# A change to a kernel

A Trainium2 kernel in raw Bass. Each change is traced through the code before it is run; then its result is given, and at the end why.

## The inputs

From the reference program:

~~~python
D_MODEL = 1024
BATCH = 1
SEQ = 512
DEPTH = 2
N_MIXERS = 2
N_RET_LAYERS = (DEPTH + 1) // 2
N_DIFF_LAYERS = DEPTH // 2
RMS_EPS = 1e-6
RET_HEADS = 4
RET_DK = D_MODEL // RET_HEADS
RET_DV = 2 * RET_DK
RET_CHUNK = 128
ROPE_BASE = 10000.0
RET_IN = 2 * RET_HEADS * RET_DK + 2 * RET_HEADS * RET_DV
DIFF_HEADS = 8
DIFF_DH = D_MODEL // (2 * DIFF_HEADS)
DIFF_DV = 2 * DIFF_DH
DIFF_IN = 4 * DIFF_HEADS * DIFF_DH + DIFF_HEADS * DIFF_DV
Q_BLOCK = 128
NEG_BIG = -1e30
REL_BUCKETS = 32
REL_MAX_EXACT = REL_BUCKETS // 2
REL_MAX_DIST = 128
D_FF = -(-8 * D_MODEL // (3 * 256)) * 256
kernel_name = "hybrid_retention_diffattn_sandwich"
_drawn_inputs = setup_inputs
def setup_inputs(seed: int = 0) -> dict:
    key = jax.random.key(seed)
    ks = jax.random.split(key, 12)
    f32 = jnp.float32
    nrm = jax.random.normal
    return {
        "x": nrm(ks[0], (BATCH, SEQ, D_MODEL), f32),
        "norm_gains": 1.0 + 0.05 * nrm(ks[1], (DEPTH, 4, D_MODEL), f32),
        "ret_w_in": nrm(ks[2], (N_RET_LAYERS, D_MODEL, RET_IN), f32) * D_MODEL ** -0.5,
        "ret_w_out": nrm(ks[3], (N_RET_LAYERS, RET_HEADS * RET_DV, D_MODEL), f32)
                     * (RET_HEADS * RET_DV) ** -0.5,
        "diff_w_in": nrm(ks[4], (N_DIFF_LAYERS, D_MODEL, DIFF_IN), f32) * D_MODEL ** -0.5,
        "diff_w_out": nrm(ks[5], (N_DIFF_LAYERS, DIFF_HEADS * DIFF_DV, D_MODEL), f32)
                      * (DIFF_HEADS * DIFF_DV) ** -0.5,
        "diff_lambda": 0.1 * nrm(ks[6], (N_DIFF_LAYERS, 4, DIFF_DH), f32),
        "diff_subln": 1.0 + 0.05 * nrm(ks[7], (N_DIFF_LAYERS, DIFF_DV), f32),
        "rel_bias_table": 0.5 * nrm(ks[8], (REL_BUCKETS, DIFF_HEADS), f32),
        "ffn_w_gate": nrm(ks[9], (DEPTH, D_MODEL, D_FF), f32) * D_MODEL ** -0.5,
        "ffn_w_up": nrm(ks[10], (DEPTH, D_MODEL, D_FF), f32) * D_MODEL ** -0.5,
        "ffn_w_down": nrm(ks[11], (DEPTH, D_FF, D_MODEL), f32) * D_FF ** -0.5,
    }
def setup_inputs(seed=0):
    import zlib
    import numpy as np
    out = dict(_drawn_inputs(seed))
    spreads = {}
    factors = {}
    for name, (base, spread) in spreads.items():
        noise = np.random.default_rng([zlib.crc32(name.encode()), seed]).standard_normal(out[name].shape)
        drawn = base * np.exp(spread * noise) if base else spread * noise
        out[name] = __import__('jax').numpy.asarray(drawn.astype(out[name].dtype))
    for name, factor in factors.items():
        out[name] = (out[name] * factor).astype(out[name].dtype)
    return out
~~~

## The kernel

This version passes the check below. Parts that the changes do not touch are left out, as marked.

~~~python
from contextlib import ExitStack
import concourse.bass as bass
import numpy as np
from concourse import mybir
F32 = mybir.dt.float32
F32R = mybir.dt.float32r
BF16 = mybir.dt.bfloat16
ACT = mybir.ActivationFunctionType
ALU = mybir.AluOpType
AX_X = mybir.AxisListType.X
P = 128
S = 512
D = 1024
ST = S // P
KT = D // P
EPS = 1e-6
BANK = 512
RET_HEADS = 4
RET_DK = D // RET_HEADS
RET_DV = 2 * RET_DK
DIFF_HEADS = 8
DIFF_DH = D // (2 * DIFF_HEADS)
DIFF_DV = 2 * DIFF_DH
GROUP = 2
GROUPS = DIFF_HEADS // GROUP
# ... lines 26 to 30 left out
UNIT = 2048
HALF = UNIT // 2
PACKED = S + 384 + P + 256
RET_OFF = {3: 0, 2: 512, 0: 896, 1: 1024}
OFF = {1: 0, 3: 256, 2: 768, 0: 1152}
RET_N = 6
RETO_U = RET_N * RET_HEADS
RETO_N = RET_HEADS * RET_DV // (2 * P)
FFN_N = FT // 2
GU_U = [RETO_U + RETO_N, 0]
DN_U = [GU_U[0] + 2 * FFN_N, 0]
DIFF_U = DN_U[0] + FFN_N
DIFF_N = 4
DIFFO_U = DIFF_U + DIFF_N * GROUPS
DIFFO_N = KT // 2
GU_U[1] = DIFFO_U + DIFFO_N
DN_U[1] = GU_U[1] + 2 * FFN_N
CLOSERS = [(RETO_U, RETO_N), (DN_U[0], FFN_N), (DIFFO_U, DIFFO_N), (DN_U[1], FFN_N)]
CLOSER_BASE = [sum(n for _, n in CLOSERS[:c]) for c in range(4)]
PRIME = 2
def build(nc, A, out):
    bias_rows = nc.dram_tensor("bias_rows", (DIFF_HEADS, 640), F32, kind="Internal").ap()
    bias_tiles = nc.dram_tensor("bias_tiles", (DIFF_HEADS, P, S), F32, kind="Internal").ap()
    with ExitStack() as ctx:
# ... lines 55 to 62 left out
        w_hi = [sb(f"w_hi{i}", [P, UNIT], F32R) for i in range(2)]
# ... lines 64 to 74 left out
        rel = sb("rel", [BUCKETS + 1, DIFF_HEADS])
        stat = [sb(f"stat{j}", [P, 33]) for j in range(GROUP)]
# ... lines 77 to 89 left out
        with ExitStack() as ffn:
            hidden = sb("hidden", [P, FT, S], within=ffn)
            sil = sb("sil", [P, 2, S], within=ffn)
            spare_hi = sb("spare_hi", [P, UNIT], F32R, ffn)
            spare_lo = sb("spare_lo", [P, UNIT], F32R, ffn)
            act_hi = [sb(f"act_hi{i}", [P, 2, S], F32R, ffn) for i in range(3)]
            act_lo = [sb(f"act_lo{i}", [P, 2, S], F32R, ffn) for i in range(3)]
        with ExitStack() as diff:
            oT = sb("oT", [P, KT, S], within=diff)
            q_hi = sb("q_hi", [P, GROUP, S], F32R, diff)
            q_lo = sb("q_lo", [P, GROUP, S], F32R, diff)
            k_hi = sb("k_hi", [P, GROUP, S], F32R, diff)
            k_lo = sb("k_lo", [P, GROUP, S], F32R, diff)
            v_parts = sb("v_parts", [P, ST, GROUP, 2, DIFF_DV], F32R, diff)
            o_n = [sb(f"o_n{j}", [P, ST, P], within=diff) for j in range(GROUP)]
            nbias = [sb(f"nbias{j}", [P, S], within=diff) for j in range(GROUP)]
            sb("under_spare", [P, 2 * UNIT], within=diff)
# ... lines 107 to 112 stand in the diff
            return ps[:, b * BANK:(b + n) * BANK]
        def scores(t, i):
# ... lines 115 to 122 stand in the diff
        w_split = sem("w_split")
        w_used = sem("w_used")
        w_pool = sem("w_pool")
        a_hi_made = sem("a_hi_made")
        a_split = sem("a_split")
# ... lines 128 to 135 left out
        nbias_in = [sem(f"nbias_in{j}") for j in range(GROUP)]
# ... lines 137 to 185 left out
        v_hi_made = sem("v_hi_made")
        v_split = sem("v_split")
        qk_mm = sem("qk_mm")
        shared_bank = sem("shared_bank")
        inputs_seen = sem("inputs_seen")
        lg_made = sem("lg_made")
# ... lines 192 to 205 left out
        o_normed = sem("o_normed")
        o_turned = sem("o_turned")
        oT_made = sem("oT_made")
# ... lines 209 to 212 left out
        gate_w = [A["ffn_w_gate"][l].rearrange("(k p) n -> p k n", p=P) for l in range(2)]
        up_w = [A["ffn_w_up"][l].rearrange("(k p) n -> p k n", p=P) for l in range(2)]
        close_w = [w.rearrange("(k p) n -> p k n", p=P) for w in (
            A["ret_w_out"][0], A["ffn_w_down"][0], A["diff_w_out"][0], A["ffn_w_down"][1])]
# ... lines 217 to 226 stand in the diff
            return bass.AP(tensor=src.tensor, offset=src.offset, ap=[[0, P], [1, n]])
        def weight_parts(slot):
            return (w_hi[slot][:], w_lo[slot][:]) if slot < 2 else (spare_hi[:], spare_lo[:])
        def last_slots(c):
            a, b = (CLOSERS[c][0] + CLOSERS[c][1] - 1) % 2, (CLOSERS[c][0] + CLOSERS[c][1]) % 2
            return (b, 2, a, b) if c == 1 else (2, b, a, 2)
        def closing_steps(c, step, eng):
            n = CLOSERS[c][1]
# ... lines 235 to 244 left out
        def _(sp):
            def load(u, slot, src, free=True):
                if free:
                    sp.wait_ge(w_split, u - 1 + PRIME)
                k, n = src.shape[1], src.shape[2]
                dst = raw[slot][:, 0:k * n].rearrange("p (k n) -> p k n", k=k)
                sp.dma_start(dst, src).then_inc(raw_in[slot], 16)
            def decay_of(h):
                sp.dma_start(decay[:], A["decay"][:, bass.ds(h * PACKED, PACKED)]).then_inc(decay_in, 16)
            def ret_columns(first, h, n, j=None):
                tiles = slice(0, KT) if j is None else slice(4 * j, 4 * j + 4)
                return ret_in_w[:, tiles, bass.ds(h * n + first, n)]
# ... lines 257 to 272 left out
            sp.wait_ge(w_split, PRIME)
# ... lines 274 to 279 left out
            def closing(c):
                u0, n = CLOSERS[c]
                def step(i, par):
                    load(u0 + i, (u0 + par) % 2, close_w[c][:, bass.ds(2 * i, 2), :])
                load(u0, u0 % 2, close_w[c][:, 0:2, :])
                gain = A["norm_gains"][c // 2]
                sp.wait_ge(pre_scaled, ST * (c + 1))
                if c:
                    sp.wait_ge(post_scaled, ST * c)
                else:
                    sp.wait_ge(qk_split, 2 * RET_HEADS)
                sp.dma_start(g_post[:], spread(gain[2 * (c % 2) + 1], D)).then_inc(gpost_in, 16)
                if c < 3:
                    nxt = A["norm_gains"][(c + 1) // 2][2 * ((c + 1) % 2)]
                    sp.dma_start(g_pre[:], spread(nxt, D)).then_inc(gpre_in, 16)
                def but_first(i, par):
                    if not (isinstance(i, int) and i == 0):
                        step(i, par)
                closing_steps(c, but_first, sp)
                for i in range(n - 3, n):
                    step(i, i)
# ... lines 301 to 305 left out
            s0, s1 = DIFF_U % 2, (DIFF_U + 1) % 2
# ... lines 307 to 312 left out
            def bias_tile(head, j):
                src = bias_tiles[bass.ds(head, 1)].rearrange("a p s -> (a p) s")
                sp.dma_start(nbias[j][:], src).then_inc(nbias_in[j], 16)
# ... lines 316 to 323 left out
            with sp.Fori(0, GROUPS - 1) as g:
# ... lines 325 to 327 left out
                for j in range(GROUP):
                    sp.wait_ge(lg_made, 16 * g + 8 * j + 8)
# ... lines 330 to 339 left out
        def _(pool):
# ... lines 341 to 343 left out
            def rsqrt(mean_sq, ms_sem, ms_n, out_ap, done, cols):
                nc.gpsimd.tensor_tensor(out_ap, mean_sq, eps[:, 0:cols], ALU.add).then_inc(ms_sem, 1)
                pool.wait_ge(ms_sem, ms_n)
                nc.gpsimd.tensor_tensor(out_ap, out_ap, expo[:, 0:cols], ALU.pow).then_inc(done, 1)
# ... lines 348 to 353 left out
            def boundary(c):
                post(c, 0)
                post(c, 1)
                if c == 3:
                    post(c, 2)
                    post(c, 3)
                    return
                pre(c + 1, 0)
                pre(c + 1, 1)
                post(c, 2)
                u = CLOSERS[c][0] + CLOSERS[c][1] + 1
                high, low = weight_parts(last_slots(c)[3])
                pool.wait_ge(w_hi_made, u + 1)
                nc.gpsimd.tensor_tensor(low[:, 0:HALF], raw[u % 2][:, 0:HALF], high[:, 0:HALF].bitcast(F32),
                                        ALU.subtract).then_inc(w_pool, 1)
                pre(c + 1, 2)
                post(c, 3)
                pre(c + 1, 3)
# ... lines 372 to 395 left out
        def _(act):
# ... lines 397 to 401 left out
            def prep(u, slot, high=None, used=None, size=UNIT):
                act.wait_ge(w_used, (u - 1 if used is None else used) + PRIME)
                act.wait_ge(raw_in[slot], 8 * (u - slot) + 16)
                high = w_hi[slot][:] if high is None else high
                nc.scalar.activation(high, raw[slot][:, 0:size], ACT.Copy).then_inc(w_hi_made, 1)
            def mean_square(src, col, done, before):
# ... lines 408 to 412 left out
                nc.scalar.activation(junk[:, 0:n], src, ACT.Square, scale=n ** -0.5, accum_out=ssq[:, col:col + 1]).then_inc(done, 1)
# ... lines 414 to 422 left out
            def pre_high(c, t):
                act.wait_ge(pre_turned, ST * c + t + 1)
                nc.scalar.activation(h_hi[:, :, t * P:(t + 1) * P],
                                     turned_rows(c, t), ACT.Copy).then_inc(h_hi_made, 1)
            def post_square(c, t):
                if t < ST - 1:
                    act.wait_ge(row_done, (ST - 1) * c + t + 1)
                else:
                    act.wait_ge(w_used, CLOSERS[c][0] + CLOSERS[c][1] + PRIME)
# ... lines 432 to 434 left out
                mean_square(bank(2 * t, 2), t, post_ssq, before)
            def boundary(c):
                nxt = CLOSERS[c][0] + CLOSERS[c][1]
                if c == 3:
                    for t in range(ST):
                        post_square(c, t)
                    return
                slots = last_slots(c)
                post_square(c, 0)
                post_square(c, 1)
                pre_square(c + 1, 0)
                pre_square(c + 1, 1)
                prep(nxt, nxt % 2, weight_parts(slots[2])[0], used=nxt - 2)
                pre_high(c + 1, 0)
                post_square(c, 2)
                pre_high(c + 1, 1)
                prep(nxt + 1, (nxt + 1) % 2, weight_parts(slots[3])[0], used=nxt - 1)
                pre_square(c + 1, 2)
                post_square(c, 3)
                pre_square(c + 1, 3)
                pre_high(c + 1, 2)
# ... lines 456 to 462 stand in the diff
                    prep(u0 + i + 1, (u0 + par + 1) % 2)
                    a_high(c, i + 1, (u0 + par + 1) % 2)
                closing_steps(c, step, act)
                slots = last_slots(c)
                a_high(c, n - 2, 2)
                prep(u0 + n - 2, (u0 + n) % 2, weight_parts(slots[0])[0], used=u0 + n - 4 if slots[0] == 2 else None)
                prep(u0 + n - 1, (u0 + n - 1) % 2, weight_parts(slots[1])[0], used=u0 + n - 3)
                a_high(c, n - 1, (u0 + n) % 2)
                boundary(c)
            def gate_up(l):
                def step(i, first=False, last=False):
                    u = GU_U[l] + 2 * i
                    if first:
                        prep(u + 2, u % 2, used=u)
                    else:
                        prep(u + 1, (GU_U[l] + 1) % 2)
                    act.wait_ge(w_used, u + 1 + PRIME)
                    act.wait_ge(hid_made, 1 + FFN_N * l + i)
                    nc.scalar.activation(sil[:], bank(0, 2).rearrange("p (a s) -> p a s", a=2), ACT.Silu)\
                        .then_inc(sil_made, 1)
                    if not first:
                        prep(u + 2, GU_U[l] % 2)
                    if last:
                        a_high(2 * l + 1, 0, (u + 2) % 2)
                step(0, first=True)
                with act.Fori(1, FFN_N - 1) as i:
                    step(i)
                step(FFN_N - 1, last=True)
# ... lines 491 to 493 left out
            prep(0, 0)
# ... lines 495 to 503 left out
            act.dma_start(bias_rows, tmp[0:DIFF_HEADS, 1, 0:640]).then_inc(bias_stored, 16)
# ... lines 505 to 507 left out
            def ret_head(h, last=False):
                u = 1 + RET_N * h
                for j in range(2):
                    prep(u + 1 + j, j)
                    act.wait_ge(rot_made, 2 * h + 1 + j)
                    nc.scalar.activation(qk_hi[:, 2 * j:2 * j + 2, :], tmp[:, 0, :].rearrange("p (a s) -> p a s", a=2),
                                         ACT.Copy).then_inc(qk_hi_made, 1)
                prep(u + 3, 0)
                for t in range(ST):
                    if t < ST - 1:
                        act.wait_ge(rv_row, (ST - 1) * h + t + 1)
                    else:
                        act.wait_ge(w_used, u + 3 + PRIME)
                    nc.scalar.activation(rv_hi[:, t, :], bank(4 + t), ACT.Copy).then_inc(rv_hi_made, 1)
                prep(u + 4, 1)
                act.wait_ge(inner_made, h + 1)
                nc.scalar.activation(in_hi[:], tmp[:].rearrange("p a d -> p (a d)")[:, 0:PACKED],
                                     ACT.Copy).then_inc(inner_hi_made, 1)
                prep(u + 5, 0)
                for t in range(ST):
                    act.wait_ge(ret_mm, ST * h + t + 1)
                    mean_square(bank(t), 8 + t, ret_ssq, [(ret_ssq, ST * h + t)] if t else [])
                if last:
                    a_high(0, 0, RETO_U % 2)
                for t in range(ST):
                    if t < ST - 1:
                        act.wait_ge(gate_row, (ST - 1) * h + t + 1)
                    else:
                        act.wait_ge(w_used, u + 5 + PRIME)
                    nc.scalar.activation(gated[:, t, :], bank(4 + t), ACT.Silu).then_inc(gate_made, 1)
                if not last:
                    prep(u + 6, 1)
                for t in range(ST):
                    act.wait_ge(y_turned, ST * h + t + 1)
                    nc.scalar.activation(yT[:, bass.ds(4 * h, 4), t * P:(t + 1) * P],
                                         bank(t).rearrange("p (a s) -> p a s", a=4), ACT.Copy).then_inc(yT_made, 1)
            with act.Fori(0, RET_HEADS - 1) as h:
                ret_head(h)
            ret_head(RET_HEADS - 1, last=True)
            closing(0)
            gate_up(0)
            closing(1)
            def q_high(j, b):
# ... lines 551 to 558 stand in the diff
                    e = lg[j][:, i, OFF[t]:OFF[t] + (t + 1) * P]
                    nc.scalar.activation(e, e, ACT.Exp, bias=stat[j][:, 4 * i + t:4 * i + t + 1], scale=-1.0,
                                         accum_out=stat[j][:, 8 + 4 * i + t:9 + 4 * i + t]).then_inc(exp_made, 1)
            def aT_high(head):
                act.wait_ge(a_turned, head + 1)
                nc.scalar.activation(aT_hi[:], turned_maps, ACT.Copy).then_inc(aT_hi_made, 1)
# ... lines 565 to 567 left out
            def oT_copy(head, j, b):
                act.wait_ge(o_turned, head + 1)
                nc.scalar.activation(oT[:, bass.ds(head, 1), :].rearrange("p a s -> p (a s)"), bank(b), ACT.Copy,
                                     scale=subg[:, 1:2]).then_inc(oT_made, 1)
            s0, s1 = DIFF_U % 2, (DIFF_U + 1) % 2
            def prep_v(u, used):
                prep(u, s0, spare_hi[:, 0:HALF], used, HALF)
                prep(u + 1, s1, spare_hi[:, HALF:UNIT], used, HALF)
            act.wait_ge(w_used, DIFF_U + 1 + PRIME)
            for j in range(GROUP):
                q_high(j, j)
            prep_v(DIFF_U + 2, DIFF_U + 1)
            act.wait_ge(w_used, DIFF_U + 2 + PRIME)
            for j in range(GROUP):
                k_high(j, 2 + j)
            with act.Fori(0, GROUPS - 1) as g:
                u = DIFF_U + 2 + DIFF_N * g
                head = 2 * g
                prep(u + 2, s0, used=u)
                exps(head, 0)
                prep(u + 3, s1, used=u)
                act.wait_ge(v_half, g + 1)
                v_high(0)
                act.wait_ge(w_used, u + 2 + PRIME)
                v_high(1)
                exps(head + 1, 1)
# ... lines 594 to 596 left out
                act.wait_ge(w_used, u + 3 + PRIME)
# ... lines 598 to 600 left out
                prep_v(u + 4, u + 2)
                act.wait_ge(k_tile, g + 1)
                k_high(0, k_bank[0])
                o_square(head + 1, 1)
# ... lines 605 to 627 stand in the diff
        def _(dve):
            nc.vector.memset(rel[BUCKETS:BUCKETS + 1, :], MASKED).then_inc(set_up, 1)
            dve.sem_inc(w_split, PRIME)
            dve.sem_inc(w_used, PRIME)
            dve.sem_inc(hid_made, 1)
            dve.sem_inc(yT_made, ST)
            dve.sem_inc(oT_made, 1)
            def low(out_ap, whole, high, done):
                nc.vector.tensor_tensor(out_ap, whole, high.bitcast(F32), ALU.subtract).then_inc(done, 1)
            def prep(u, slot, place=None):
                high, rest = weight_parts(slot if place is None else place)
                dve.wait_ge(w_hi_made, u + 1)
                low(rest, raw[slot][:], high, w_split)
# ... lines 641 to 652 left out
            def pre_low(c, t):
                dve.wait_ge(h_hi_made, ST * c + t + 1)
                low(h_lo[:, :, t * P:(t + 1) * P], turned_rows(c, t),
                    h_hi[:, :, t * P:(t + 1) * P], h_split)
            def post_scale(c, t):
# ... lines 658 to 664 left out
                nc.vector.scalar_tensor_tensor(out=tmp[:, POST_PLACE[t], :], in0=bank(2 * t, 2),
# ... lines 666 to 671 left out
            def boundary(c):
                for t in range(2 if c < 3 else ST):
                    post_scale(c, t)
                    post_add(c, t)
                if c == 3:
                    return
                nxt = CLOSERS[c][0] + CLOSERS[c][1]
                slots = last_slots(c)
                pre_scale(c + 1, 0)
                pre_scale(c + 1, 1)
                prep(nxt, nxt % 2, slots[2])
                pre_low(c + 1, 0)
                post_scale(c, 2)
                pre_low(c + 1, 1)
                post_add(c, 2)
                dve.wait_ge(w_hi_made, nxt + 2)
                dve.wait_ge(w_pool, c + 1)
                high, rest = weight_parts(slots[3])
                low(rest[:, HALF:UNIT], raw[(nxt + 1) % 2][:, HALF:UNIT], high[:, HALF:UNIT], w_split)
                post_scale(c, 3)
                post_add(c, 3)
                pre_scale(c + 1, 2)
                pre_scale(c + 1, 3)
                pre_low(c + 1, 2)
                pre_low(c + 1, 3)
# ... lines 697 to 703 stand in the diff
                    prep(u0 + i + 1, (u0 + par + 1) % 2)
                    a_low(c, i + 1, (u0 + par + 1) % 2)
                closing_steps(c, step, dve)
                slots = last_slots(c)
                a_low(c, n - 2, 2)
                prep(u0 + n - 2, (u0 + n) % 2, slots[0])
                prep(u0 + n - 1, (u0 + n - 1) % 2, slots[1])
                a_low(c, n - 1, (u0 + n) % 2)
                boundary(c)
            def gate_up(l):
                def step(i, first=False, last=False):
                    u = GU_U[l] + 2 * i
                    if not first:
                        prep(u + 1, (GU_U[l] + 1) % 2)
                    prep(u + 2, GU_U[l] % 2)
                    if last:
                        a_low(2 * l + 1, 0, (u + 2) % 2)
                    dve.wait_ge(sil_made, FFN_N * l + i + 1)
                    dve.wait_ge(w_used, u + 2 + PRIME)
                    nc.vector.tensor_tensor(hidden[:, bass.ds(2 * i, 2), :], sil[:],
                                            bank(2, 2).rearrange("p (a s) -> p a s", a=2), ALU.mult)\
                        .then_inc(hid_made, 1)
                step(0, first=True)
                with dve.Fori(1, FFN_N - 1) as i:
                    step(i)
                step(FFN_N - 1, last=True)
# ... lines 730 to 732 left out
            prep(0, 0)
# ... lines 734 to 738 left out
            nc.vector.tensor_copy(tmp[0:DIFF_HEADS, 1, 0:640], ps[0:DIFF_HEADS, 6 * BANK:6 * BANK + 640]).then_inc(bias_cp, 1)
# ... lines 740 to 755 left out
            def ret_head(h, last=False):
# ... lines 757 to 759 left out
                for j in range(2):
                    prep(u + 1 + j, j)
                    dve.wait_ge(w_used, u + 1 + j + PRIME)
# ... lines 763 to 775 left out
                for t in range(ST):
                    dve.wait_ge(rv_hi_made, ST * h + t + 1)
                    low(rv_lo[:, t, :], bank(4 + t), rv_hi[:, t, :], rv_split)
                prep(u + 4, 1)
# ... lines 780 to 784 left out
                low(in_lo[:], inner, in_hi[:], inner_split)
                prep(u + 5, 0)
                if last:
                    a_low(0, 0, RETO_U % 2)
                dve.wait_ge(ret_rstd, h + 1)
                for t in range(ST):
                    dve.wait_ge(gate_made, ST * h + t + 1)
                    nc.vector.scalar_tensor_tensor(out=gated[:, t, :], in0=bank(t), scalar=rstd[:, 8 + t:9 + t],
                                                   in1=gated[:, t, :], op0=ALU.mult, op1=ALU.mult).then_inc(y_made, 1)
                if not last:
                    prep(u + 6, 1)
            with dve.Fori(0, RET_HEADS - 1) as h:
                ret_head(h)
            ret_head(RET_HEADS - 1, last=True)
            closing(0)
            gate_up(0)
            closing(1)
            def q_low(head, j, b):
                dve.wait_ge(q_hi_made, head + 1)
                nc.vector.scalar_tensor_tensor(out=q_lo[:, j, :], in0=bank(b), scalar=-(DIFF_DH ** -0.5),
                                               in1=q_hi[:, j, :].bitcast(F32), op0=ALU.mult,
                                               op1=ALU.subtract).then_inc(q_split, 1)
# ... lines 807 to 816 stand in the diff
                nc.vector.memset(stat[j][:, 32:33], 0.0).then_inc(inputs_seen, 1)
                dve.wait_ge(lam_made, 3)
                for n, (t, i) in enumerate(ORDER):
                    w = (t + 1) * P
                    nc.vector.tensor_tensor_reduce(out=lg[j][:, i, OFF[t]:OFF[t] + w], in0=scores(t, i),
                                                   in1=nbias[j][:, S - w:S], scale=1.0, scalar=3e38,
                                                   op0=ALU.add, op1=ALU.min,
                                                   accum_out=stat[j][:, 4 * i + t:4 * i + t + 1]).then_inc(lg_made, 1)
            def over_sums(head, j):
                st = stat[j]
                dve.wait_ge(inputs_seen, head + 1)
                dve.wait_ge(exp_made, 8 * head + 8)
                nc.vector.reciprocal(st[:, 16:24], st[:, 8:16]).then_inc(recip_made, 1)
                dve.wait_ge(recip_made, head + 1)
                nc.vector.tensor_scalar(st[:, 20:24], st[:, 20:24], lam[:, 5:6], None, ALU.mult).then_inc(lam_scaled, 1)
# ... lines 832 to 838 left out
            def aT_low(head):
                dve.wait_ge(aT_hi_made, head + 1)
                low(aT_lo[:], turned_maps, aT_hi[:], aT_split)
            def o_sum(head, j):
                dve.wait_ge(o_mm, head + 1)
                parts = bank(o_bank[j], 2).rearrange("p (t a d) -> p t d a", t=ST, a=2)
                nc.vector.tensor_reduce(o_n[j][:], parts, AX_X, ALU.add).then_inc(o_summed, 1)
            def o_norm(head, j):
# ... lines 847 to 850 left out
                nc.vector.tensor_tensor(o_n[j][:], o_n[j][:],
                                        st[:, 28:32].unsqueeze(2).to_broadcast([P, ST, P]), ALU.mult)\
                    .then_inc(o_normed, 1)
            s0, s1 = DIFF_U % 2, (DIFF_U + 1) % 2
# ... lines 855 to 861 left out
            for j in range(GROUP):
                k_low(j, j, 2 + j)
            with dve.Fori(0, GROUPS - 1) as g:
# ... lines 865 to 867 left out
                prep(u + 2, s0)
                over_sums(head, 0)
                prep(u + 3, s1)
                v_low(g, 0)
                attn(head, 0)
                v_low(g, 1)
                logits(head + 1, 1)
                q_low(head + 2, 0, q_bank[0])
                over_sums(head + 1, 1)
# ... lines 877 to 887 left out
            g, head = GROUPS - 1, DIFF_HEADS - GROUP
            logits(head, 0)
            prep(DIFFO_U, s0)
            over_sums(head, 0)
# ... lines 892 to 908 stand in the diff
        def _(pe):
            def three(out_ap, a_hi, a_lo, b_hi, b_lo, start, stop):
                nc.tensor.matmul(out_ap, a_hi, b_hi, start=start, stop=False)
                nc.tensor.matmul(out_ap, a_hi, b_lo, start=False, stop=False)
                return nc.tensor.matmul(out_ap, a_lo, b_hi, start=False, stop=stop)
            def column_tile(w, m, out_bank, cols=slice(0, S)):
                wh, wl = (x.rearrange("p (k n) -> p k n", k=KT)[:, :, m * P:(m + 1) * P] for x in w)
                for k in range(KT):
                    mm = three(bank(out_bank)[:, cols], wh[:, k, :], wl[:, k, :], h_hi[:, k, cols], h_lo[:, k, cols],
                               k == 0, k == KT - 1)
                return mm
            def columns(u, slot, banks):
                pe.wait_ge(w_split, u + 1 + PRIME)
                for m in range(2):
                    mm = column_tile(weight_parts(slot), m, banks[m])
                mm.then_inc(w_used, 1)
            def row_tile(w, t, tiles, out_ap, n, first):
                wh, wl = (x.rearrange("p (k n) -> p k n", k=tiles) for x in w)
                at = slice(t * P, (t + 1) * P)
                for k in range(tiles):
                    kk = first + k
                    mm = three(out_ap, h_hi[:, kk, at], h_lo[:, kk, at], wh[:, k, :], wl[:, k, :], kk == 0, kk == KT - 1)
                return mm
            def ret_rows(u, slot, half, before=None, row_sem=None):
                pe.wait_ge(w_split, u + 1 + PRIME)
                for t in range(ST):
                    if before:
                        before(t)
                    mm = row_tile(weight_parts(slot), t, 4, bank(4 + t), RET_DV, 4 * half)
                    if row_sem is not None and t < ST - 1:
                        mm.then_inc(row_sem, 1)
                mm.then_inc(w_used, 1)
            def turn_rows(c, t):
                pe.wait_ge(pre_scaled, ST * c + t + 1)
                if c == 0 and t >= 2:
                    pe.wait_ge(h_split, t - 1)
                rows = turned_rows(c, t)
# ... lines 946 to 985 stand in the diff
                        mm.then_inc(row_done, 1)
            def after_closing(c):
                u = CLOSERS[c][0] + CLOSERS[c][1]
                for half in range(2):
                    cols = slice(half * 256, half * 256 + 256)
                    pe.wait_ge(h_split, ST * (c + 1) + 2 * half + 2)
                    for j in range(2):
                        pe.wait_ge(w_split, u + j + 1 + PRIME)
                        for m in range(2):
                            mm = column_tile(weight_parts(last_slots(c)[2 + j]), m, 2 * j + m, cols)
                            if half == 0 and (j, m) == (1, 0):
                                turn_rows(c + 1, 2)
                                turn_rows(c + 1, 3)
                        if half:
                            mm.then_inc(w_used, 1)
# ... lines 1001 to 1014 left out
            for at, n in ((0, BANK), (BANK, 640 - BANK)):
                mm = nc.tensor.matmul(ps[0:DIFF_HEADS, 6 * BANK + at:6 * BANK + at + n], rel[:],
# ... lines 1017 to 1022 left out
            pe.wait_ge(w_split, 1 + PRIME)
# ... lines 1024 to 1028 left out
            mm.then_inc(w_used, 1)
# ... lines 1030 to 1035 left out
            def ret_head(h, last=False):
# ... lines 1037 to 1042 left out
                for m in (0, 1, 3, 2):
                    n = (ST - m) * P
                    at = RET_OFF[ST - 1 - m]
# ... lines 1046 to 1052 left out
                for t in range(ST):
                    for m in range(t + 1):
                        at = RET_OFF[ST - 1 - m] + (t - m) * P
# ... lines 1056 to 1076 left out
            def between_ffn(l):
                def between(m):
# ... lines 1079 to 1084 left out
            def attention_scores(head, j):
                pe.wait_ge(q_split, head + 1)
                pe.wait_ge(k_split, head + 1)
                for n, pair in enumerate(PAIRS):
                    if n == len(PAIRS) - 1:
                        pe.wait_ge(shared_bank, head + 1)
                    for part in range(3):
                        for t, i in pair:
                            d = slice(DIFF_DH * i, DIFF_DH * (i + 1))
                            q = (q_hi, q_hi, q_lo)[part][d, j, t * P:(t + 1) * P]
                            k = (k_hi, k_lo, k_hi)[part][d, j, 0:(t + 1) * P]
# ... lines 1096 to 1098 left out
                mm.then_inc(qk_mm, 1)
            def turn_maps(head, j):
                for t in range(ST):
                    pe.wait_ge(attn_made, ST * head + t + 1)
                    for k in range(t + 1):
                        at = slice(OFF[t] + k * P, OFF[t] + (k + 1) * P)
                        mm = nc.tensor.transpose(turned_maps[:, at], lg[j][:, 0, at], ident[:])
                mm.then_inc(a_turned, 1)
            def attention_out(head, j):
                pe.wait_ge(aT_split, head + 1)
                for t in range(ST):
                    o = bank(o_bank[j], 2)[:, t * 2 * P:(t + 1) * 2 * P]
                    for k in range(t + 1):
                        at = slice(OFF[t] + k * P, OFF[t] + (k + 1) * P)
                        v = v_parts[:, k, j].rearrange("p a d -> p (a d)")
                        nc.tensor.matmul(o, aT_hi[:, at], v, start=k == 0, stop=False)
                        mm = nc.tensor.matmul(o, aT_lo[:, at], v, start=False, stop=k == t)
                mm.then_inc(o_mm, 1)
            def turn_o(head, j, b):
                pe.wait_ge(o_normed, head + 1)
# ... lines 1119 to 1127 stand in the diff
            pe.wait_ge(k_split, GROUP)
            with pe.Fori(0, GROUPS - 1) as g:
                u = DIFF_U + 2 + DIFF_N * g
                head = 2 * g
                attention_scores(head, 0)
                pe.wait_ge(oT_made, head + 1)
                pe.wait_ge(w_split, u + 2 + PRIME)
                v_tiles(0).then_inc(v_half, 1)
                v_tiles(1).then_inc(w_used, 2)
                pe.wait_ge(lg_made, 8 * head + 8)
                attention_scores(head + 1, 1)
                pe.wait_ge(w_split, u + 3 + PRIME)
                column_tile(weight_parts(s0), 0, q_bank[0]).then_inc(q_tile, 1)
                pe.wait_ge(v_split, 2 * g + 2)
                pe.wait_ge(lg_made, 8 * head + 16)
                turn_maps(head, 0)
                column_tile(weight_parts(s0), 1, q_bank[1]).then_inc(w_used, 1)
                attention_out(head, 0)
                turn_maps(head + 1, 1)
                pe.wait_ge(w_split, u + 4 + PRIME)
                pe.wait_ge(q_split, head + 4)
                column_tile(weight_parts(s1), 0, k_bank[0]).then_inc(k_tile, 1)
                attention_out(head + 1, 1)
# ... lines 1151 to 1157 stand in the diff
            pe.wait_ge(w_split, u + 2 + PRIME)
# ... lines 1159 to 1181 stand in the diff
POST_PLACE = (0, 1, 1, 0)
def pre_place(c, t):
    return 2 if c == 0 else (2, 0, 2, 1)[t]
PAIRS = [[(1, 0), (0, 1)], [(3, 0), (3, 1)], [(2, 0), (2, 1)], [(0, 0), (1, 1)]]
ORDER = sum(PAIRS, [])
def constants():
    f32 = np.float32
    half = RET_DK // 2
    inv = f32(10000.0) ** (-np.arange(half, dtype=f32) / f32(half))
# ... lines 1191 to 1195 left out
    for m in range(ST):
        n = (ST - m) * P
        d = np.arange(n)[None, :] - key
        at = RET_OFF[ST - 1 - m]
        decay[:, :, at:at + n] = np.where(d >= 0, np.exp(np.maximum(d, 0) * log_gamma[:, None, None]), 0.0)
# ... lines 1201 to 1225 left out
~~~

## The check

Each version is built for the chip and then run in the instruction-level simulator with its race detector on. The run must end, and the outputs must be finite and agree with the reference within bounds. A version can fail by a data race, a semaphore race, a deadlock, NaN or inf, wrong values, a read of memory that it has not written, or a refusal by the build. The simulator fills memory that was never written with NaN and refuses most reads of bytes that still belong to an earlier tile.

## Change 1, to the kernel above

~~~diff
--- before.py
+++ after.py
@@ -107,6 +107,7 @@
             aT_hi = sb("aT_hi", [P, PACKED], F32R, diff)
             aT_lo = sb("aT_lo", [P, PACKED], F32R, diff)
             lg0 = sb("lg0", [P, 2, PACKED], within=diff)
+        act_parts = [*zip(act_hi, act_lo), (q_hi, q_lo), (k_hi, k_lo)]
         lg = [lg0[:], tmp[:].rearrange("p a d -> p (a d)")[:, 0:2 * PACKED].rearrange("p (i n) -> p i n", i=2)]
         ps = ctx.enter_context(nc.psum_tensor("ps", [P, 8 * BANK], F32))
         def bank(b, n=1):
@@ -115,8 +116,9 @@
             at = 4 * BANK + 256 * i if t == 1 else 2 * BANK * i + OFF[t] - 256
             return ps[:, at:at + (t + 1) * P]
         turned_maps = ps[:, 4 * BANK + 256:7 * BANK]
+        oT_bank = (5, 6)
+        last_oT_bank = (4, 6)
         o_bank = (1, 5)
-        oT_bank = ((5, 6), (6, 7))
         q_bank, k_bank, v_bank = (7, 0), (0, 7), (5, 6)
         raw_in = [sem(f"raw_in{i}") for i in range(2)]
         w_hi_made = sem("w_hi_made")
@@ -217,10 +219,11 @@
         def turned_rows(c, t):
             b = 2 * (t % 2) if c == 0 else 2 * t
             return bank(b, 2).rearrange("p (k s) -> p k s", k=KT)
-        def v_rows(t):
-            return bank(v_bank[t // 2])[:, 256 * (t % 2):256 * (t % 2) + 256]
-        def two_rows(half):
-            return bank(v_bank[half]).rearrange("p (t j n) -> p t j n", t=2, j=GROUP)
+        def v_rows(t, last=False):
+            b = 7 if last and t >= 2 else v_bank[t // 2]
+            return bank(b)[:, 256 * (t % 2):256 * (t % 2) + 256]
+        def two_rows(half, last=False):
+            return bank(7 if last and half else v_bank[half]).rearrange("p (t j n) -> p t j n", t=2, j=GROUP)
         def o_part(j, part):
             return bank(o_bank[j], 2).rearrange("p (t a d) -> p t a d", t=ST, a=2)[:, :, part, :]
         def spread(src, n):
@@ -456,7 +459,7 @@
                 pre_high(c + 1, 3)
             def a_high(c, i, slot):
                 src = (yT, hidden, oT, hidden)[c]
-                nc.scalar.activation(act_hi[slot][:], src[:, bass.ds(2 * i, 2), :], ACT.Copy).then_inc(a_hi_made, 1)
+                nc.scalar.activation(act_parts[slot][0][:], src[:, bass.ds(2 * i, 2), :], ACT.Copy).then_inc(a_hi_made, 1)
             def closing(c):
                 u0, n = CLOSERS[c]
                 def step(i, par):
@@ -551,8 +554,8 @@
                 nc.scalar.activation(q_hi[:, j, :], bank(b), ACT.Copy, scale=-(DIFF_DH ** -0.5)).then_inc(q_hi_made, 1)
             def k_high(j, b):
                 nc.scalar.activation(k_hi[:, j, :], bank(b), ACT.Copy).then_inc(k_hi_made, 1)
-            def v_high(half):
-                nc.scalar.activation(v_parts[:, 2 * half:2 * half + 2, :, 0, :], two_rows(half), ACT.Copy).then_inc(v_hi_made, 1)
+            def v_high(half, last=False):
+                nc.scalar.activation(v_parts[:, 2 * half:2 * half + 2, :, 0, :], two_rows(half, last), ACT.Copy).then_inc(v_hi_made, 1)
             def exps(head, j):
                 for n, (t, i) in enumerate(ORDER):
                     act.wait_ge(lg_made, 8 * head + n + 1)
@@ -605,23 +608,30 @@
                 act.wait_ge(w_used, u + 4 + PRIME)
                 k_high(1, k_bank[1])
                 for j in range(GROUP):
-                    oT_copy(head + j, j, oT_bank[0][j])
+                    oT_copy(head + j, j, oT_bank[j])
             g, head, u = GROUPS - 1, DIFF_HEADS - GROUP, DIFFO_U - 2
             prep(DIFFO_U, s0, used=u)
             exps(head, 0)
             act.wait_ge(v_half, g + 1)
             v_high(0)
+            prep(DIFFO_U + 1, s1, used=u)
+            act.wait_ge(qk_mm, head + 2)
+            a_high(2, 0, 3)
+            exps(head + 1, 1)
             act.wait_ge(w_used, u + 2 + PRIME)
-            v_high(1)
-            exps(head + 1, 1)
+            v_high(1, last=True)
             aT_high(head)
+            a_high(2, 1, 4)
+            prep(DIFFO_U + 2, s0, spare_hi[:], used=DIFFO_U)
             o_square(head, 0)
             aT_high(head + 1)
+            oT_copy(head, 0, last_oT_bank[0])
             o_square(head + 1, 1)
-            a_high(2, 0, DIFFO_U % 2)
-            for j in range(GROUP):
-                oT_copy(head + j, j, oT_bank[1][j])
-            closing(2)
+            a_high(2, 2, 2)
+            oT_copy(head + 1, 1, last_oT_bank[1])
+            prep(DIFFO_U + 3, s1, w_hi[s0][:], used=DIFFO_U + 1)
+            a_high(2, 3, 0)
+            boundary(2)
             gate_up(1)
             closing(3)
         @block.vector
@@ -697,7 +707,8 @@
             def a_low(c, i, slot):
                 src = (yT, hidden, oT, hidden)[c]
                 dve.wait_ge(a_hi_made, CLOSER_BASE[c] + i + 1)
-                low(act_lo[slot][:], src[:, bass.ds(2 * i, 2), :], act_hi[slot][:], a_split)
+                high, rest = act_parts[slot]
+                low(rest[:], src[:, bass.ds(2 * i, 2), :], high[:], a_split)
             def closing(c):
                 u0, n = CLOSERS[c]
                 def step(i, par):
@@ -807,10 +818,10 @@
             def k_low(head, j, b):
                 dve.wait_ge(k_hi_made, head + 1)
                 low(k_lo[:, j, :], bank(b), k_hi[:, j, :], k_split)
-            def v_low(g, half):
+            def v_low(g, half, last=False):
                 dve.wait_ge(v_hi_made, 2 * g + half + 1)
                 at = slice(2 * half, 2 * half + 2)
-                low(v_parts[:, at, :, 1, :], two_rows(half), v_parts[:, at, :, 0, :], v_split)
+                low(v_parts[:, at, :, 1, :], two_rows(half, last), v_parts[:, at, :, 0, :], v_split)
             def logits(head, j):
                 dve.wait_ge(qk_mm, head + 1)
                 dve.wait_ge(nbias_in[j], 8 * (head - j) + 16)
@@ -892,17 +903,23 @@
             v_low(g, 0)
             attn(head, 0)
             logits(head + 1, 1)
-            v_low(g, 1)
+            a_low(2, 0, 3)
+            prep(DIFFO_U + 1, s1)
+            over_sums(head + 1, 1)
+            v_low(g, 1, last=True)
             aT_low(head)
-            over_sums(head + 1, 1)
             attn(head + 1, 1)
+            a_low(2, 1, 4)
             o_sum(head, 0)
             aT_low(head + 1)
             o_norm(head, 0)
+            prep(DIFFO_U + 2, s0, 2)
             o_sum(head + 1, 1)
-            a_low(2, 0, DIFFO_U % 2)
             o_norm(head + 1, 1)
-            closing(2)
+            a_low(2, 2, 2)
+            prep(DIFFO_U + 3, s1, s0)
+            a_low(2, 3, 0)
+            boundary(2)
             gate_up(1)
             closing(3)
         @block.tensor
@@ -946,40 +963,44 @@
                 for k in range(KT):
                     mm = nc.tensor.transpose(rows[:, k, :], tmp[:, pre_place(c, t), k * P:(k + 1) * P], ident[:])
                 mm.then_inc(pre_turned, 1)
-            def closing(c, order, between=None):
-                u0, n = CLOSERS[c]
-                def row(i, slot, act_slot, t, start=False, stop=False):
-                    wh, wl = (w.rearrange("p (k n) -> p k n", k=2) for w in weight_parts(slot))
-                    at = slice(t * P, (t + 1) * P)
-                    for k in range(2):
-                        for half in range(2):
-                            cols = slice(half * BANK, (half + 1) * BANK)
-                            mm = three(bank(2 * t + half), act_hi[act_slot][:, k, at], act_lo[act_slot][:, k, at],
-                                       wh[:, k, cols], wl[:, k, cols], start and k == 0, stop and k == 1)
-                    return mm
-                def ready(i):
-                    pe.wait_ge(w_split, u0 + i + 1 + PRIME)
-                    pe.wait_ge(a_split, CLOSER_BASE[c] + i + 1)
+            def bank_part(weights, acts, b, k, start, stop):
+                at, cols = slice(b // 2 * P, (b // 2 + 1) * P), slice(b % 2 * BANK, (b % 2 + 1) * BANK)
+                wh, wl = (w.rearrange("p (k n) -> p k n", k=2) for w in weights)
+                return three(bank(b), acts[0][:, k, at], acts[1][:, k, at], wh[:, k, cols], wl[:, k, cols], start, stop)
+            def row(slot, act_slot, t, start=False, stop=False):
+                for k in range(2):
+                    for half in range(2):
+                        mm = bank_part(weight_parts(slot), act_parts[act_slot], 2 * t + half, k,
+                                       start and k == 0, stop and k == 1)
+                return mm
+            def ready(c, i):
+                pe.wait_ge(w_split, CLOSERS[c][0] + i + 1 + PRIME)
+                pe.wait_ge(a_split, CLOSER_BASE[c] + i + 1)
+            def closing(c, order, between):
+                u0 = CLOSERS[c][0]
                 def step(i, par):
-                    ready(i)
+                    ready(c, i)
                     first = isinstance(i, int) and i == 0
                     slot = (u0 + par) % 2
                     for m, t in enumerate(order if first else range(ST)):
-                        if first and between:
+                        if first:
                             between(m)
-                        mm = row(i, slot, slot, t, first)
+                        mm = row(slot, slot, t, first)
                     mm.then_inc(w_used, 1)
                 closing_steps(c, step, pe)
+                last_rows(c, LAST_ROWS)
+            def last_rows(c, rows):
+                u0, n = CLOSERS[c]
                 slots = last_slots(c)
-                places = ((slots[2], slots[2]), (slots[0], 2), (slots[1], (u0 + n) % 2))
-                for m, t in LAST_ROWS:
+                places = ((slots[2], slots[2]), (slots[0], 2), (slots[1], (u0 + n) % 2 if c != 2 else 0))
+                for m, t in rows:
                     if t == 0:
-                        ready(n - 3 + m)
+                        ready(c, n - 3 + m)
                     if c < 3 and (m, t) == (2, 2):
                         turn_rows(c + 1, 0)
                     if c < 3 and (m, t) == (1, 3):
                         turn_rows(c + 1, 1)
-                    mm = row(n - 3 + m, *places[m], t, stop=m == 2)
+                    mm = row(*places[m], t, stop=m == 2)
                     if t == ST - 1:
                         mm.then_inc(w_used, 1)
                     elif m == 2:
@@ -1119,9 +1140,9 @@
                 for t in range(ST):
                     mm = nc.tensor.transpose(bank(b)[:, t * P:(t + 1) * P], o_n[j][:, t, :], ident[:])
                 mm.then_inc(o_turned, 1)
-            def v_tiles(half):
+            def v_tiles(half, last=False):
                 for t in (2 * half, 2 * half + 1):
-                    mm = row_tile(weight_parts(2), t, KT, v_rows(t), 256, 0)
+                    mm = row_tile(weight_parts(2), t, KT, v_rows(t, last), 256, 0)
                 return mm
             s0, s1 = DIFF_U % 2, (DIFF_U + 1) % 2
             after_closing(1)
@@ -1151,7 +1172,7 @@
                 column_tile(weight_parts(s1), 1, k_bank[1]).then_inc(w_used, 1)
                 pe.wait_ge(o_normed, head + 2)
                 for j in range(GROUP):
-                    turn_o(head + j, j, oT_bank[0][j])
+                    turn_o(head + j, j, oT_bank[j])
             g, head, u = GROUPS - 1, DIFF_HEADS - GROUP, DIFFO_U - 2
             attention_scores(head, 0)
             pe.wait_ge(oT_made, head + 1)
@@ -1159,23 +1180,34 @@
             v_tiles(0).then_inc(v_half, 1)
             pe.wait_ge(lg_made, 8 * head + 8)
             attention_scores(head + 1, 1)
-            v_tiles(1).then_inc(w_used, 2)
+            v_tiles(1, last=True).then_inc(w_used, 2)
+            def ahead(i, banks):
+                ready(2, i)
+                for b in banks:
+                    for k in range(2):
+                        mm = bank_part(weight_parts(i), act_parts[3 + i], b, k, (i, k) == (0, 0), False)
+                return mm
+            pe.wait_ge(lg_made, 8 * head + 16)
+            pe.wait_ge(v_split, 2 * g + 1)
+            turn_maps(head, 0)
+            ahead(0, (0, 3))
             pe.wait_ge(v_split, 2 * g + 2)
-            pe.wait_ge(lg_made, 8 * head + 16)
-            turn_maps(head, 0)
+            ahead(0, (7,))
             attention_out(head, 0)
             turn_maps(head + 1, 1)
+            ahead(1, (0, 3, 7))
             attention_out(head + 1, 1)
-            def between_diff(m):
-                if m == 1:
-                    pe.wait_ge(o_normed, head + 2)
-                if m == 2:
-                    for j in range(GROUP):
-                        turn_o(head + j, j, oT_bank[1][j])
-                if m == 3:
-                    pe.wait_ge(oT_made, DIFF_HEADS + 1)
-            pe.wait_ge(o_normed, head + 1)
-            closing(2, (0, 2, 1, 3), between_diff)
+            turn_o(head, 0, last_oT_bank[0])
+            for i in range(2):
+                ahead(i, (1, 2))
+            turn_o(head + 1, 1, last_oT_bank[1])
+            pe.wait_ge(oT_made, head + 2)
+            ahead(0, (4, 5))
+            pe.wait_ge(oT_made, head + 3)
+            ahead(0, (6,)).then_inc(w_used, 1)
+            last_rows(2, [(1, 0), (1, 1), (2, 0), (2, 1)])
+            ahead(1, (4, 5, 6)).then_inc(w_used, 1)
+            last_rows(2, [(1, 2), (2, 2), (1, 3), (2, 3)])
             gate_up(1)
             closing(3, (2, 3, 0, 1), between_ffn(1))
 LAST_ROWS = [(0, 0), (0, 1), (1, 0), (1, 1), (2, 0), (2, 1), (0, 2), (1, 2), (0, 3), (2, 2), (1, 3), (2, 3)]
~~~

### Trace

1. Diff, in order.
- `act_parts`: pairs 0 to 2 are the act tiles, 3 is `(q_hi, q_lo)`, 4 is `(k_hi, k_lo)`.
- `oT_bank` becomes (5, 6); `last_oT_bank` is (4, 6).
- `v_rows`/`two_rows`: `last` moves the second V half to bank 7.
- ACT `a_high`, DVE `a_low`: index `act_parts`.
- ACT tail: unit DIFFO_U+1 is prepared early, output-projection operands go to pairs 3, 4, 2, 0, weights to the slots, the spare and `w_hi[s0]`; `closing(2)` becomes `boundary(2)`.
- DVE tail: the matching low halves.
- PE: `bank_part`, `row`, `ready`, `last_rows` split out of `closing`.
- PE tail: `ahead(i, banks)` interleaves units 0 and 1 of the projection with attention; then `last_rows(2, ...)`.

2. Constants. D_FF = 11*256 = 2816, so 22 tiles of 128 and FFN_N = 11. RETO_U = 24, RETO_N = 8, GU_U[0] = 32, DN_U[0] = 54, DIFF_U = 65, DIFFO_U = 65+16 = 81, GU_U[1] = 85. Then `s0, s1 = DIFF_U % 2, (DIFF_U + 1) % 2` gives s0 = 1, s1 = 0. In the tail g = 3, head = 6, u = 79. `last_slots(2)`: a = 84 % 2 = 0, b = 1, result (2, 1, 0, 2).

3. Is FT = 22 consistent, since its line is left out? The ffn prefix is 22*2048 + 4096 = 49152 bytes. The diff prefix is oT 16384, q and k 4*4096, v_parts 8192, o_n 4096, nbias 4096, also 49152, so `under_spare` lies exactly under the spares. That supports 22.

4. Do the new operand places overlap live data? From 65536: act_hi 0, 1, 2 at 65536, 69632, 73728; act_lo at 77824, 81920, 86016. aT_hi is 65536 to 70656, aT_lo to 75776, lg0 to 86016. Units 0 and 1 avoid these by using q and k. `a_high(2, 0, 3)` overwrites q_hi after `act.wait_ge(qk_mm, head + 2)`, i.e. 8, the last score product. DVE writes q_lo only after that a_hi_made increment. k in pair 4 follows the same order. Pairs 2 and 0 come after `o_square(head + 1, 1)`, whose waits are left out, so that overlap is not judged. The first two pairs close on the qk_mm wait.

5. Banks. Scores use 0 to 3 (t=3, 2, 0) and half of 4 and beyond (t=1, bank 4). `ahead(0, (0, 3))` follows `pe.wait_ge(lg_made, 64)`, when all logits have been read. Bank 7 follows `v_split` >= 8, the last V read. turned_maps spans the second half of bank 4 through 6; V half 0 in bank 5 is finished at `v_split` >= 7. Banks 1, 2 hold head 6's output until `turn_o(head, 0, ...)`, which waits o_normed >= 7. Bank 4, used by the oT transpose of head 6, is touched by `ahead(0, (4, 5))` after oT_made >= 8 (start 1, seven heads), and bank 6 after 9. The starts (k = 0, i = 0) occur once per bank. Banks hold.

6. Semaphore numbers. w_used before the tail's V step stands for units through 78, i.e. 81; `v_tiles(1, last=True)` adds 2, giving 83 = u+2+PRIME. Both `prep(..., used=u)` ask for 81, met. `ahead(0, (6,))` gives 84, matching used=DIFFO_U+1 for unit 84 (82+2). `last_rows` increments only at t = 3, for units 2 and 3, after unit 1. These totals agree.

7. Which weight slot does `ahead` read? Question: does `weight_parts(i)` match unit 81+i? ACT does `prep(DIFFO_U, s0, used=u)`: unit 81 goes to w_hi[1], DVE's low to w_lo[1]. ACT `prep(DIFFO_U + 1, s1, used=u)` puts unit 82 in w_hi[0]. `ahead(0, ...)` uses `weight_parts(0)` = w_hi[0], w_lo[0]: unit 82, not 81. `ahead(1, ...)` reads slot 1, unit 81. The generic step has `slot = (u0 + par) % 2`, which is 1 for unit 81, so the slots are swapped. SP's `load(u0, u0 % 2, ...)` confirms raw[1] holds unit 81, so no swap upstream cancels it.

8. Does a wait still order the early read of slot 0? `ready(2, 0)` waits w_split >= 81+1+2 = 84, met by unit 81's low, and a_split for operand 0. DVE order: `logits(head + 1, 1)`, `a_low(2, 0, 3)`, then `prep(DIFFO_U + 1, s1)`, which writes w_lo[0] and raises w_split to 85. PE's waits before `ahead(0, (0, 3))` are lg_made 64 (before a_low), v_split 7 (earlier), attn_made for head 6 (earlier), w_split 84, and a_split from a_low. None reaches the write of w_lo[0]. The other direction: DVE's prep waits w_hi_made >= 83, and ACT's needed only w_used 81 and the raw load. So `three(...)` in banks 0 and 3 reads w_lo[0] unordered with DVE's 2048-element write. The a_split increment releases PE just as that write is next in DVE's queue. w_hi[0] itself was written on ACT ahead of `a_high(2, 0, 3)`, so only the low half is exposed.

9. The later reads. `ahead(0, (7,))` waits v_split 8, after DVE's prep, so it is ordered yet uses unit 82's weights for channel tiles 0 and 1. After `ahead(0, (6,)).then_inc(w_used, 1)`, ACT's `prep(DIFFO_U + 3, s1, w_hi[s0][:], ...)` overwrites w_hi[1] with unit 84. `last_rows(..., (2, 0), ...)` waits for that split, and then `ahead(1, (4, 5, 6))` reads slot 1, by now unit 84. Products would be wrong even without the race.

10. Weighing. The swap leads to an unordered read/write of w_lo[0] first, in the first `ahead` call, and wrong products later in the output. The unordered pair exists on every schedule because no semaphore connects the two, and the race detector should meet it before any output comparison. Forecast: a data race on w_lo[0], with wrong values as the alternative.

Verdict before the run: it fails with a data race (chance of passing: 3 in 100).

### Result

The version failed with a data race.

~~~text
RaceCondition: Single-core race (core 0)
READ(w_lo0) without proper synchronization with prior op WRITE(w_lo0) which is DVE instruction #484, but this READ is only synchronized with DVE instructions through #483.
Prior Instruction I-2174 : DVE TensorTensor wait:S[w_hi_made]>=83 out=[dt.float32r@w_lo0_set:[[2048, 128], [1, 2048]]] in=[dt.float32@raw0_set:[[2048, 128], [1, 2048]], dt.float32@w_hi0_set:[[2048, 128], [1, 2048]]] op=AluOpType.subtract  update:S[w_split]++1
Current Instruction I-5063 :  PE Matmult out=[dt.float32@ps_set:[[4096, 128], [1, 512]]] in=[dt.float32r@w_lo0_set:[[2048, 128], [1, 512]], dt.float32r@q_hi_set:[[1024, 128], [1, 128]]] start_tensor_calc=False stop_tensor_calc=False tile_size=(128, 128) tile_position=(0, 0) 
~~~

## Trying a fix

Step 7 found it: `weight_parts(i)` reads slot 0 for unit 81, which lies in slot 1. The message's PE Matmult reads `w_lo0` with `q_hi` before DVE #484, the `prep` of unit 82 waiting `w_hi_made` >= 83. The repair must map both units to `s0`, `s1`.

~~~diff
--- before.py
+++ after.py
@@ -1186,5 +1186,5 @@
                 for b in banks:
                     for k in range(2):
-                        mm = bank_part(weight_parts(i), act_parts[3 + i], b, k, (i, k) == (0, 0), False)
+                        mm = bank_part(weight_parts((s0, s1)[i]), act_parts[3 + i], b, k, (i, k) == (0, 0), False)
                 return mm
             pe.wait_ge(lg_made, 8 * head + 16)
~~~

Unit 81 is now read from slot 1, covered by w_split 84, and unit 82 from slot 0, covered by 85. Unit 84 enters slot 1 only after w_used 84, unit 85 enters slot 0 after 85, both behind the last reads. No count or space changes. The risk left is a hidden fault in the reuse of `act_hi[2]` over the attention tiles, which rests on left-out waits in `o_square`; that seems the smaller chance. Chance of passing: 85 in 100.

The patched version passed the check.

The run confirms that `(s0, s1)[i]` removes the race and lets the outputs agree with the reference; the patched version was not run on a chip. The patch cures the fault, adds no wait and gives up nothing of the change. The cause's "before DVE #484" misreads the message: it lists that write as the prior instruction, and says only that the read is not ordered after it. The reuse of `act_hi[2]` does not rest on left-out waits alone: before `a_high(2, 2, 2)`, `oT_copy(head, 0, ...)` waits `o_turned` >= 7, and PE raises it in `turn_o(head, 0, ...)`, which it issues after both `turn_maps` and both `attention_out` calls of the tail. The printed code shows no second place to mend.

## Why change 1 failed

The deciding rule is that the slot read must be the one that holds the intended unit, and that the waits before the read must order it after the write of that slot. It comes from the code's indices and from the message. Before the change, `closing` took the slot from `(u0 + par) % 2` and paired it with `ready(i)` for the same unit, so parity and wait agreed.

A chip would be harmed: the wrong weight unit multiplies the operand even where timing is kind, and the Trainium skill's page "Trainium Architecture — The Big Picture" calls unsynchronised concurrent access to one memory a real hazard.

The trace in hindsight. The forecast was right, and by the real cause. Steps 7 and 8 decided it, and they hold. Step 5 is false in "half of 4": the t = 1 scores lie at 2048 and 2304, 256 columns each, and fill all of bank 4. The bank conclusions stand. Step 4 left pairs 2 and 0 open on the left-out lines of `o_square`, but the printed `o_turned` wait in `oT_copy` already places them behind PE's last reads of the attention tiles; the patched version keeps those places and passes. Step 9's wrong products were never compared, since the race ended the run first. The patched version lacks them: `ahead(0, ...)` reads slot 1 before unit 84 replaces it, and `ahead(1, ...)` reads slot 0.

To carry over. When steps of a loop are unrolled by hand and address double-buffered weights by their step number, compute the parity of the first unit and check that each slot read holds the intended unit and that a wait orders the read after that slot was written.
